# A change to a kernel

A Trainium2 kernel in raw Bass. Each change is traced through the code before it is run; then its result is given, and at the end why.

## The inputs

From the reference program:

~~~python
D_MODEL = 1024
BATCH = 1
SEQ = 256
DEPTH = 2
CHUNK = 64
Q_BLOCK = 128
ROPE_THETA = 500000.0
NORM_EPS = 1e-6
NEG_INF = -1e30
N_EVEN = (DEPTH + 1) // 2
N_ODD = DEPTH // 2
H_A = 8
Q_LORA = 256
KV_LORA = 128
NOPE_A = 64
ROPE_A = 32
V_A = 64
H_B = 8
DH_B = 64
ROT_B = DH_B // 4
H_IDX = 8
D_IDX = 32
ROT_IDX = D_IDX // 4
TOPK_MAX = 256
EVEN_SPLIT_SIZES = (Q_LORA, KV_LORA, ROPE_A, H_B * DH_B, H_B * DH_B, H_B * DH_B, H_IDX * D_IDX, D_IDX, H_IDX)
IN_EVEN = sum(EVEN_SPLIT_SIZES)
MIX_EVEN = H_A * V_A + H_B * DH_B
H_C = 8
DH_C = 64
ROT_C = DH_C // 4
IN_ODD = 3 * H_C * 2 * DH_C
MIX_ODD = H_C * 2 * DH_C
D_FF = 2816
N_EXP = 8
TOP_E = 2
D_FF_E = 3584
kernel_name = 'hybrid_mla_dsa_diffattn_moe_streaming'
_drawn_inputs = setup_inputs
def setup_inputs(seed: int = 0) -> dict:
    key = jax.random.key(seed)
    keys = jax.random.split(key, 32)
    kl = [keys[i] for i in range(32)]
    f32 = jnp.float32
    def w(i, shape, fan_in):
        return jax.random.normal(kl[i], shape, f32) * fan_in ** -0.5
    def gain(i, shape):
        return 1.0 + 0.02 * jax.random.normal(kl[i], shape, f32)
    E, O = N_EVEN, N_ODD
    return {
        'x': jax.random.normal(kl[0], (BATCH, SEQ, D_MODEL), f32),
        'ev_norm_mix': gain(1, (E, D_MODEL)),
        'ev_w_in': w(2, (E, D_MODEL, IN_EVEN), D_MODEL),
        'ev_g_q_lat': gain(3, (E, Q_LORA)),
        'ev_w_uq': w(4, (E, Q_LORA, H_A * (NOPE_A + ROPE_A)), Q_LORA),
        'ev_g_kv_lat': gain(5, (E, KV_LORA)),
        'ev_w_ukv': w(6, (E, KV_LORA, H_A * (NOPE_A + V_A)), KV_LORA),
        'ev_g_idx_k': gain(7, (E, D_IDX)),
        'ev_w_out': w(8, (E, MIX_EVEN, D_MODEL), MIX_EVEN),
        'ev_norm_ffn': gain(9, (E, D_MODEL)),
        'ev_w_gate': w(10, (E, D_MODEL, D_FF), D_MODEL),
        'ev_w_up': w(11, (E, D_MODEL, D_FF), D_MODEL),
        'ev_w_down': w(12, (E, D_FF, D_MODEL), D_FF),
        'od_norm_mix': gain(13, (O, D_MODEL)),
        'od_w_qkv': w(14, (O, D_MODEL, IN_ODD), D_MODEL),
        'od_lambda_q1': 0.1 * jax.random.normal(kl[15], (O, DH_C), f32),
        'od_lambda_k1': 0.1 * jax.random.normal(kl[16], (O, DH_C), f32),
        'od_lambda_q2': 0.1 * jax.random.normal(kl[17], (O, DH_C), f32),
        'od_lambda_k2': 0.1 * jax.random.normal(kl[18], (O, DH_C), f32),
        'od_g_sub': gain(19, (O, 2 * DH_C)),
        'od_w_out': w(20, (O, MIX_ODD, D_MODEL), MIX_ODD),
        'od_norm_ffn': gain(21, (O, D_MODEL)),
        'od_w_router': w(22, (O, D_MODEL, N_EXP), D_MODEL),
        'od_w_gate_e': w(23, (O, N_EXP, D_MODEL, D_FF_E), D_MODEL),
        'od_w_up_e': w(24, (O, N_EXP, D_MODEL, D_FF_E), D_MODEL),
        'od_w_down_e': w(25, (O, N_EXP, D_FF_E, D_MODEL), D_FF_E),
        'final_norm': gain(26, (D_MODEL,)),
    }
def setup_inputs(seed=0):
    import zlib
    import numpy as np
    out = dict(_drawn_inputs(seed))
    spreads = {}
    factors = {'ev_g_q_lat': 3.838,
     'od_norm_mix': 2.691,
     'final_norm': 22.131,
     'od_lambda_k1': 3.233,
     'od_lambda_k2': 5.143,
     'od_g_sub': 3.308,
     'od_norm_ffn': 3.071}
    for name, (base, spread) in spreads.items():
        noise = np.random.default_rng([zlib.crc32(name.encode()), seed]).standard_normal(out[name].shape)
        drawn = base * np.exp(spread * noise) if base else spread * noise
        out[name] = __import__('jax').numpy.asarray(drawn.astype(out[name].dtype))
    for name, factor in factors.items():
        out[name] = (out[name] * factor).astype(out[name].dtype)
    return out
~~~

## The kernel

This version passes the check below. Parts that the changes do not touch are left out, as marked.

~~~python
import math
from contextlib import ExitStack
import concourse.bass as bass
from concourse import mybir
ALU = mybir.AluOpType
ACT = mybir.ActivationFunctionType
AX = mybir.AxisListType
F32 = mybir.dt.float32
F32R = mybir.dt.float32r
I32 = mybir.dt.int32
U32 = mybir.dt.uint32
P = 128
S, D = 256, 1024
T = S // P
KC = D // P
EPS = 1e-6
# ... lines 17 to 19 left out
H = 8
NOPE, ROPE_A, V_A = 64, 32, 64
# ... lines 22 to 24 left out
D_FF, D_FF_E, N_EXP = 2816, 3584, 8
# ... lines 26 to 32 left out
RAW, HL = 7, 3
TW = 2048
# ... lines 35 to 40 left out
T_MOE = T_OUT1 + 4
AHEAD = 3
# ... lines 43 to 55 stand in the diff
def ffn_tiles(n):
# ... lines 57 to 66 left out
def job_tiles(n):
    if n == 0:
        return [0, 1], [2, 3], []
    b = 4 + 6 * (n - 1)
    if n < E_STEPS:
        return [b, b + 1], [b + 2, b + 3], [b + 4, b + 5]
    return [], [], [b, b + 1]
def trunk(nc, a):
    x_in, consts_in, rope_in, out = a["x"], a["consts"], a["rope"], a["out"]
    with ExitStack() as ctx:
        base = 16512
        limit = 229368
        def at(name, offset, shape, dt=F32):
            return nc.alloc_sbuf_tensor_at(name, shape, dt, offset=offset).ap()
        top = [base]
        def sb(name, shape, dt=F32):
            size = 4
            for n in shape[1:]:
                size *= n
            o = top[0]
            top[0] = (o + size + 31) // 32 * 32
            assert top[0] <= limit, (name, top[0])
            return at(name, o, shape, dt), o
        def sem(name):
            return ctx.enter_context(nc.semaphore(name))
        raw, _ = sb("raw", [P, RAW, TW])
        w_hi, _ = sb("w_hi", [P, HL, TW], F32R)
        w_lo, _ = sb("w_lo", [P, HL, TW], F32R)
        x, _ = sb("x_sb", [P, T, D])
        xt_hi, xt_at = sb("xt_hi", [P, KC, S], F32R)
        xt_lo, _ = sb("xt_lo", [P, KC, S], F32R)
        z, z_at = sb("z", [P, T, ZW])
        qa, qa_at = sb("qa", [P, T, H, NOPE + ROPE_A])
        ka, ka_at = sb("ka", [P, T, H, NOPE + ROPE_A])
        qk_t, qk_at = sb("qk_t", [P, 2, KC, S])
# ... lines 102 to 104 left out
        pt, _ = sb("pt", [P, 2, 2, P])
        cst, _ = sb("cst", [P, N_CONST])
        rope, _ = sb("rope_sb", [P, T, N_ROT])
        key_mask, _ = sb("key_mask", [P, T, S])
        gains, _ = sb("gains", [P, N_GAINS])
        stat, _ = sb("stat", [P, 96])
        sums, _ = sb("sums", [P, 64])
        peak, _ = sb("peak", [P, 4, 2])
# ... lines 113 to 120 stand in the diff
        lat_hi = at("lat_hi", qk_at, [P, 3, S], F32R)
        lat_lo = at("lat_lo", qk_at + 3072, [P, 3, S], F32R)
        qb_t = at("qb_t", xt_at + 4096, [P, 4, S])
        kb_t = at("kb_t", xt_at + 12288, [P, 4, S])
        ob_hi = at("ob_hi", qk_at, [P, 4, S], F32R)
# ... lines 126 to 138 left out
        xg_tok = at("xg_tok", xt_at + 8192, [P, D])
        zeros = at("zeros", qa_at, [P, D])
        gain_row = at("gain_row", idx_at, [P, D])
        y_hi = at("y_hi", qa_at, [P, D], F32R)
        y_lo = at("y_lo", qa_at + 4096, [P, D], F32R)
# ... lines 144 to 153 stand in the diff
        wr = at("wr", pr_at + 4096, [P, KC, N_EXP])
        wr_hi = at("wr_hi", pr_at + 4352, [P, KC, N_EXP], F32R)
        wr_lo = at("wr_lo", pr_at + 4608, [P, KC, N_EXP], F32R)
        final_gain = at("final_gain", pr_at, [P, D])
# ... lines 158 to 160 left out
        junk = at("junk", sc_at + 2048, [P, D])
        ident = cst[:, K_ID:K_ID + P]
        iota = cst[:, K_IOTA:K_IOTA + P]
        tri = cst[:, K_TRI:K_TRI + P]
        iota_e = cst[:, K_E:K_E + 8]
        ones, _ = sb("ones", [P, P])
        ones_r, _ = sb("ones_r", [P, P], F32R)
        tri_r, _ = sb("tri_r", [P, P], F32R)
        iota_1, _ = sb("iota_1", [P, P])
        chose_r, _ = sb("chose_r", [P, T, 8], F32R)
        hidden = [cst[:, K_HID:K_HID + P], cst[:, K_HID + P:K_HID + P + S]]
        B = [nc.alloc_psum_tensor(f"bank{i}", [P, 512], F32).ap() for i in range(8)]
# ... lines 173 to 179 left out
        tile_used = sem("tile_used")
# ... lines 181 to 183 left out
        squares = sem("squares")
        var_ready = sem("var_ready")
        root_ready = sem("root_ready")
# ... lines 187 to 190 left out
        inv_ready = sem("inv_ready")
# ... lines 192 to 194 left out
        o_t = sem("o_t")
        o_filled_hi = sem("o_filled_hi")
# ... lines 197 to 240 left out
        hi_gathered = sem("hi_gathered")
# ... lines 242 to 248 stand in the diff
        m_t = sem("m_t")
        m_thi = sem("m_thi")
        m_tlo = sem("m_tlo")
        sel_ready = sem("sel_ready")
# ... lines 253 to 255 left out
        sel_turned = sem("sel_turned")
        sel_t_ready = sem("sel_t_ready")
        y_hi_ready = sem("y_hi_ready")
        y_lo_ready = sem("y_lo_ready")
        scattered = sem("scattered")
        added = sem("added")
        late_landed = sem("late_landed")
        zeros_set = sem("zeros_set")
        rows_cleared = sem("rows_cleared")
        gain_row_landed = sem("gain_row_landed")
        rows_scaled = sem("rows_scaled")
# ... lines 267 to 273 stand in the diff
        w_in, w_out0, w_qkv, w_out1 = a["ev_w_in"][0], a["ev_w_out"][0], a["od_w_qkv"][0], a["od_w_out"][0]
# ... lines 275 to 318 left out
        def _(sp):
            sp.dma_start(x[:, :, :], x_in[0].rearrange("(b p) d -> p b d", p=P)).then_inc(x_landed, 16)
            for i, (chunks, width, src) in enumerate(PRE):
# ... lines 322 to 328 stand in the diff
                for n in range(E_STEPS + 1):
                    g, u, d = job_tiles(n)
                    srcs = [gate_w[:, 4 * k:4 * k + 4, 512 * n:512 * n + 512] for k in range(len(g))]
                    srcs += [up_w[:, 4 * k:4 * k + 4, 512 * n:512 * n + 512] for k in range(len(u))]
# ... lines 333 to 339 stand in the diff
                            s = (T_MOE + i) % RAW
                            sp.wait_ge(lo_ready, j * JOB + T_MOE + i - RAW + 1)
# ... lines 342 to 361 stand in the diff
        def _(act):
            act.dma_start(cst[:, :], consts_in).then_inc(cst_landed, 16)
            act.dma_start(gain_rows[G_MIX0:G_MIX0 + 8, :], a["ev_norm_mix"][0].rearrange("(c p) -> c p", p=P)).then_inc(mix_landed, 16)
            def hi_part(i, size=None):
                size = size_of[i] if size is None else size
                act.wait_ge(raw_landed[i % RAW], 16 * (i // RAW + 1))
                if i >= HL:
                    act.wait_ge(tile_used, i - HL + 1)
                act.activation(w_hi[:, i % HL, 0:size], raw[:, i % RAW, 0:size], ACT.Copy).then_inc(hi_ready, 1)
            def job_hi(j, i):
                g = T_MOE + i
                act.wait_ge(raw_landed[g % RAW], j * (16 * JOB // RAW) + 16 * (g // RAW + 1))
                act.wait_ge(tile_used, j * JOB + g - HL + 1)
                act.activation(w_hi[:, g % HL, :], raw[:, g % RAW, :], ACT.Copy).then_inc(hi_ready, 1)
            counts = {"squares": 0, "var": 0}
            def token_squares(col):
                for b in range(T):
                    if b:
                        act.wait_ge(squares, counts["squares"])
                    act.activation(junk, x[:, b], ACT.Square, scale=1.0 / 32, accum_out=stat[:, col + b:col + b + 1])\
                       .then_inc(squares, 1)
                    counts["squares"] += 1
            def root(c0, n):
                counts["var"] += 1
                act.wait_ge(var_ready, counts["var"])
                act.activation(stat[:, c0:c0 + n], stat[:, c0:c0 + n], ACT.Sqrt).then_inc(root_ready, 1)
# ... lines 388 to 675 left out
            for b in range(T):
                act.wait_ge(xn_split_lo, b + 1)
                act.activation(xn[:, b], xn[:, b], ACT.Copy, scale=stat[:, 6 + b:7 + b]).then_inc(rows_scaled, 1)
            act.wait_ge(chosen, 2)
            act.activation(moe_s[:, 32:34], moe_s[:, 32:34], ACT.Exp).then_inc(gate_exp, 1)
            def take_next(j):
                act.wait_ge(tile_used, j * JOB + T_MOE + job_tiles(E_STEPS - 1)[1][-1] + 1)
                for k in range(2):
# ... lines 684 to 694 stand in the diff
                        if i >= AHEAD:
                            job_hi(j, i)
                    if g:
                        act.wait_ge(tile_used, j * JOB + T_MOE + g[-1] + 1)
                        if n:
                            act.wait_ge(m_h, j * E_STEPS + n)
# ... lines 701 to 707 stand in the diff
                           .then_inc(m_thi, 1)
                    if n == E_STEPS:
                        job_hi(j, d[1])
# ... lines 711 to 729 stand in the diff
                    ("ev_norm_ffn", G_FFN0, 8), ("od_norm_mix", G_MIX1, 8), ("od_g_sub", G_SUB, 1),
# ... lines 731 to 734 left out
            pool.dma_start(g_idx, a["ev_g_idx_k"].to_broadcast([P, D_IDX])).then_inc(small_landed, 16)
            for k, name in enumerate(("od_lambda_q1", "od_lambda_k1", "od_lambda_q2", "od_lambda_k2")):
                pool.dma_start(lam_in[:, k], a[name].to_broadcast([P, DH])).then_inc(small_landed, 16)
            pool.memset(ones[:, :], 1.0).then_inc(ones_set, 1)
# ... lines 739 to 743 left out
            def rotate(qk, n):
# ... lines 745 to 755 left out
                pool.tensor_tensor(x1, x1, t2, ALU.subtract)
                pool.tensor_tensor(x2, x2, t1, ALU.add).then_inc(qk_roped, 1)
            rotate(z[:, :, Q_B:V_B].rearrange("p b (n d) -> p b n d", n=2 * H), 2 * H)
            pool.wait_ge(x_added, 1)
            pool.memset(zeros, 0.0).then_inc(zeros_set, 1)
# ... lines 761 to 766 stand in the diff
# ... lines 767 to 769 left out
            for n in range(2 * H):
# ... lines 771 to 773 left out
                pool.tensor_scalar(p_1, p_1, stat[:, COEF + n:COEF + n + 1], None, ALU.mult).then_inc(weighed, 1)
                pool.wait_ge(weighed, n + 1)
                pool.tensor_tensor(p_0, p_0, p_1, ALU.add).then_inc(mixed, 1)
# ... lines 777 to 782 left out
            pool.dma_start(final_gain[:, :], a["final_norm"].rearrange("(o d) -> o d", o=1).to_broadcast([P, D]))\
                .then_inc(late_landed, 16)
            pool.dma_start(gain_row, a["od_norm_ffn"].to_broadcast([P, D])).then_inc(gain_row_landed, 16)
            pool.wait_ge(rows_scaled, T)
            pool.wait_ge(rows_known, 1)
            pool.wait_ge(rows_cleared, 16 * COLS)
            for b in range(T):
# ... lines 790 to 795 stand in the diff
            def link(ins):
                steps[0] += 1
                ins.then_inc(v_step, 1)
                dve.wait_ge(v_step, steps[0])
            def lo_part(i):
                size = size_of[i]
                dve.wait_ge(hi_ready, i + 1)
                dve.tensor_tensor(w_lo[:, i % HL, 0:size], raw[:, i % RAW, 0:size], w_hi[:, i % HL, 0:size].bitcast(F32),
                                  ALU.subtract).then_inc(lo_ready, 1)
            def job_lo(j, i):
                g = T_MOE + i
                dve.wait_ge(hi_ready, j * JOB + g + 1)
                dve.tensor_tensor(w_lo[:, g % HL, :], raw[:, g % RAW, :], w_hi[:, g % HL, :].bitcast(F32), ALU.subtract)\
                   .then_inc(lo_ready, 1)
            counts = {"squares": 0, "root": 0, "chunks": 0, "inverse": 0}
            def inverse_root(c0, n, squared, scale=1.0):
                counts["squares"] += squared
                dve.wait_ge(squares, counts["squares"])
                dve.tensor_scalar(stat[:, c0:c0 + n], stat[:, c0:c0 + n], scale, EPS, ALU.mult, ALU.add).then_inc(var_ready, 1)
                counts["root"] += 1
                dve.wait_ge(root_ready, counts["root"])
                dve.reciprocal(stat[:, c0:c0 + n], stat[:, c0:c0 + n]).then_inc(inv_ready, 1)
                counts["inverse"] += 1
                dve.wait_ge(inv_ready, counts["inverse"])
# ... lines 820 to 1147 left out
            turn(18, 2, lambda g: turn_c(1, 0, g))
            head_norm(0, 2)
            turn(20, 2, lambda g: turn_c(1, 1, g))
            lo_part(T_OUT1)
            dve.wait_ge(rows_cleared, 16 * COLS)
            def beside_second(i):
                if i == 1:
                    qkv_unit(5)
                elif i == 2:
# ... lines 1157 to 1170 left out
            dve.tensor_scalar(iota_1, iota, 1.0, None, ALU.add).then_inc(iota_ready, 1)
            dve.wait_ge(wr_split, 4)
            dve.tensor_tensor(wr_lo[:, :, :], wr[:, :, :], wr_hi[:, :, :].bitcast(F32), ALU.subtract).then_inc(wr_split_lo, 1)
# ... lines 1174 to 1176 left out
            def gain_rows_of(b):
                dve.wait_ge(x_added, 6 + 2 * b)
                dve.tensor_tensor(xn[:, b], x[:, b], gain_row, ALU.mult).then_inc(rows_gained, 1)
            gain_rows_of(0)
            fill_block(0, lambda c: G_FFN1 + c)
# ... lines 1182 to 1193 stand in the diff
                    e = dve.tensor_tensor(xg_lo[:, 4 * k:4 * k + 4, :], B[1 + 2 * k].rearrange("p (c t) -> p c t", c=4),
                                          xg_hi[:, 4 * k:4 * k + 4, :].bitcast(F32), ALU.subtract)
                e.then_inc(xg_lo_ready, 1)
            def small(c, n=16):
                return moe_s[:, c:c + n]
# ... lines 1199 to 1208 stand in the diff
                link(dve.max(top[:, b], lg[:, b]))
                link(dve.max_index(top_i[:, b], top[:, b], lg[:, b]))
                link(dve.tensor_copy(pick[:, b], top_i[:, b, 0:2]))
                dve.tensor_scalar(pick_0[:, b], iota_e, pick[:, b, 0:1], None, ALU.is_equal)
                link(dve.tensor_scalar(tmp[:, b], iota_e, pick[:, b, 1:2], None, ALU.is_equal))
                dve.tensor_tensor(chose_r[:, b], pick_0[:, b], tmp[:, b], ALU.add).then_inc(chosen, 1)
# ... lines 1215 to 1220 left out
            chose = chose_r[:, :, :].bitcast(F32)
# ... lines 1222 to 1225 left out
            for b in range(T):
                one = dve.tensor_scalar(sel[:, b, :], iota_1, spot[:, b, 0:1], None, ALU.is_equal)
            one.then_inc(sel_ready, 1)
            for b in range(T):
                dve.wait_ge(xn_split, b + 1)
# ... lines 1231 to 1294 stand in the diff
                    if d:
                        dve.wait_ge(m_thi, j * E_STEPS + n)
# ... lines 1297 to 1342 stand in the diff
                pe.matmul(out_ap, l_hi, r_hi, start=first, stop=False)
                pe.matmul(out_ap, l_hi, r_lo, start=False, stop=False)
                return pe.matmul(out_ap, l_lo, r_hi, start=False, stop=last)
# ... lines 1346 to 1798 left out
            def gather_first(part, half):
# ... lines 1800 to 1803 left out
                m.then_inc(hi_gathered if part is xn_hi else gathered, 1)
            def turn_next(j):
                pe.wait_ge(x_rows_landed, j * 16 + 16)
                for half in range(2):
# ... lines 1808 to 1815 stand in the diff
            pe.wait_ge(sel_ready, 1)
# ... lines 1817 to 1819 left out
# ... lines 1820 to 1828 stand in the diff
                        pe.wait_ge(hi_ready, j * JOB + g + 1)
# ... lines 1830 to 1832 left out
                        pe.wait_ge(lo_ready, j * JOB + g + 1)
# ... lines 1834 to 1836 left out
                        m.then_inc(tile_used, 1)
                def turn_h(n):
# ... lines 1839 to 1846 stand in the diff
                pe.wait_ge(xg_lo_ready, j + 1)
                for n in range(E_STEPS + 1):
                    g, u, d = job_tiles(n)
                    if g:
# ... lines 1851 to 1858 stand in the diff
                        if n:
                            pe.wait_ge(m_h, j * E_STEPS + n)
# ... lines 1861 to 1866 stand in the diff
# ... lines 1867 to 1869 left out
                            pe.wait_ge(lo_ready, j * JOB + k + 1)
                            for c in range(4):
                                m = with_lo(B[5 + half][:, :], ht_hi[:, c, turned(n - 1)], lo_of(k, c, 512), n == E_STEPS and c == 3)
# ... lines 1873 to 1892 stand in the diff
# ... lines 1893 to 1919 left out
    return c, np.concatenate(r, axis=1).astype(np.float32)
# ... lines 1921 to 1936 left out
~~~

## The check

Each version is built for the chip and then run in the instruction-level simulator with its race detector on. The run must end, and the outputs must be finite and agree with the reference within bounds. A version can fail by a data race, a semaphore race, a deadlock, NaN or inf, wrong values, a read of memory that it has not written, or a refusal by the build. The simulator fills memory that was never written with NaN and refuses most reads of bytes that still belong to an earlier tile.

## Change 1, to the kernel above

~~~diff
--- before.py
+++ after.py
@@ -43,13 +43,15 @@
 E_STEPS = D_FF_E // 512
 JOB = 6 * E_STEPS
 MAX_OVER = 3
-COLS = N_EXP + MAX_OVER + 1
-SLOTS = COLS * P
+COLS = N_EXP + MAX_OVER
+SLOTS = (COLS + 1) * P
+EMPTY = COLS * P
+LAST = N_EXP - 1
 FILL_FFN, FILL_QKV, FILL_MOE = 8, 24, 40
 QKV_COLS = [0, 1024, 2048, 512, 1536, 2560]
 NEXT_X = 20
 assert JOB % RAW == 0 and JOB % HL == 0
-COEF, RECIP_1, HEAD_MS, LAM, NEG_LAM = 16, 32, 64, 80, 84
+COEF, RECIP_1, HEAD_MS, LAM, NEG_LAM, LAST_MS = 16, 32, 64, 80, 84, 88
 G_MIX0, G_QL, G_KV, G_FFN0, G_MIX1, G_SUB, G_FFN1, N_GAINS = 0, 8, 10, 11, 19, 27, 28, 36
 K_ID, K_IOTA, K_TRI, K_HID, K_E, N_CONST = 0, 128, 256, 384, 768, 776
 R_16, R_8, R_4, N_ROT = 0, 32, 48, 56
@@ -113,8 +115,9 @@
         recip, _ = sb("recip", [P, 8])
         top8, _ = sb("top8", [P, 8])
         over, _ = sb("over", [P, 5], I32)
-        rows, _ = sb("rows", [P, 2 * T], U32)
+        rows, _ = sb("rows", [P, 4 * T], U32)
         x_rows = nc.dram_tensor("x_rows", [SLOTS, D], F32, kind="Internal").ap()
+        y_rows = nc.dram_tensor("y_rows", [SLOTS, D], F32, kind="Internal").ap()
         xn = at("xn", z_at + 16384, [P, T, D])
         sg = at("sg", z_at, [P, T, 512])
         hh = at("hh", z_at + 4096, [P, T, 512])
@@ -144,10 +147,9 @@
         sel = at("sel", qa_at + 8192, [P, T, P], F32R)
         sel_t = at("sel_t", qa_at + 9216, [P, S], F32R)
         ident_r = at("ident_r", qa_at + 10240, [P, P], F32R)
-        place = at("place", qa_at + 10752, [P, T, COLS])
-        gate = at("gate", qa_at + 10752 + 96, [P, T, COLS])
-        place_now = at("place_now", qa_at + 10944, [P, T])
-        gate_now = at("gate_now", qa_at + 10976, [P, T])
+        y = at("y", qa_at, [P, D])
+        y_got = at("y_got", qk_at, [P, 2 * T, D])
+        gained = at("gained", xt_at + 8192, [P, 512])
         moe_s = at("moe_s", pr_at + 4928, [P, 240])
         top_i = at("top_i", pr_at + 4864, [P, T, 8], U32)
         over_s = at("over_s", sc_at + 1024, [P, 144])
@@ -242,7 +244,11 @@
         rows_gained = sem("rows_gained")
         gate_exp = sem("gate_exp")
         places = sem("places")
-        place_copied = sem("place_copied")
+        y_out = sem("y_out")
+        y_stored = sem("y_stored")
+        y_rows_known = sem("y_rows_known")
+        y_got_landed = sem("y_got_landed")
+        rows_all_stored = sem("rows_all_stored")
         routed = sem("routed")
         m_silu = sem("m_silu")
         m_h = sem("m_h")
@@ -267,7 +273,9 @@
         rows_known = sem("rows_known")
         rows_sent = sem("rows_sent")
         x_rows_landed = sem("x_rows_landed")
+        half_gained = sem("half_gained")
         done = sem("done")
+        done_1 = sem("done_1")
         stored = sem("stored")
         def col_tile(w, half, c0, width):
             return w.rearrange("(c p) f -> p c f", p=P)[:, 4 * half:4 * half + 4, c0:c0 + width]
@@ -322,7 +330,7 @@
                 if i >= RAW:
                     sp.wait_ge(lo_ready, i - RAW + 1)
                 sp.dma_start(slot(raw, i % RAW, chunks, width), src).then_inc(raw_landed[i % RAW], 16)
-            def load(j, e, wanted):
+            def load(j, e, wanted, last=False):
                 gate_w = a["od_w_gate_e"][0, bass.ds(e, 1)].rearrange("o (c p) f -> p (o c) f", p=P)
                 up_w = a["od_w_up_e"][0, bass.ds(e, 1)].rearrange("o (c p) f -> p (o c) f", p=P)
                 down_w = a["od_w_down_e"][0, bass.ds(e, 1)].rearrange("o (c p) f -> p (o c) f", p=P)
@@ -333,7 +341,7 @@
                     srcs += [down_w[:, 4 * n - 4:4 * n, 512 * k:512 * k + 512] for k in range(len(d))]
                     for i, src in zip(g + u + d, srcs):
                         if i in wanted:
-                            if i == NEXT_X:
+                            if i == NEXT_X and not last:
                                 sp.wait_ge(rows_sent, 16 * 2 * T)
                                 sp.wait_ge(gathered, j * 2 + 2)
                                 sp.dma_start(xg_tok, x_rows[bass.ds((j + 1) * P, P)]).then_inc(x_rows_landed, 16)
@@ -342,20 +350,20 @@
                             sp.dma_start(slot(raw, s, 4, 512), src).then_inc(raw_landed[s], 16)
             head, rest = range(2), range(2, JOB)
             load(0, 0, head)
-            with sp.Fori(0, N_EXP - 1) as j:
+            with sp.Fori(0, LAST - 1) as j:
                 load(j, j, rest)
                 load(j + 1, j + 1, head)
-            load(N_EXP - 1, N_EXP - 1, rest)
-            sp.wait_ge(routed, 1)
+            load(LAST - 1, LAST - 1, rest)
+            sp.wait_ge(routed, 2)
             n_over = sp.value_load(over[0:1, 0:1], min_val=0, max_val=MAX_OVER)
-            load(N_EXP, sp.value_load(over[0:1, 1:2], min_val=0, max_val=N_EXP - 1), head)
+            load(LAST, sp.value_load(over[0:1, 1:2], min_val=0, max_val=N_EXP - 1), head)
             with sp.If(n_over > 0):
                 with sp.Fori(0, n_over) as i:
-                    load(i + N_EXP, sp.value_load(over[0:1, bass.ds(i + 1, 1)], min_val=0, max_val=N_EXP - 1), rest)
-                    load(i + (N_EXP + 1), sp.value_load(over[0:1, bass.ds(i + 2, 1)], min_val=0, max_val=N_EXP - 1), head)
-            load(n_over + N_EXP, 0, range(2, AHEAD))
+                    load(i + LAST, sp.value_load(over[0:1, bass.ds(i + 1, 1)], min_val=0, max_val=N_EXP - 1), rest)
+                    load(i + N_EXP, sp.value_load(over[0:1, bass.ds(i + 2, 1)], min_val=0, max_val=N_EXP - 1), head)
+            load(n_over + LAST, LAST, rest, last=True)
             for b in range(T):
-                sp.wait_ge(done, b + 1)
+                sp.wait_ge(done if b == 0 else done_1, 2 - b)
                 sp.dma_start(out[0].rearrange("(b p) d -> b p d", p=P)[b], x[:, b]).then_inc(stored, 16)
             sp.wait_ge(stored, 16 * T)
         @block.scalar
@@ -684,11 +692,7 @@
                     act.wait_ge(gathered, j * 2 + 2 + k + 1)
                     act.activation(xg_hi[:, 4 * k:4 * k + 4, :], B[1 + 2 * k].rearrange("p (c t) -> p c t", c=4), ACT.Copy)\
                        .then_inc(xg_hi_ready, 1)
-            def take_turned(j):
-                act.wait_ge(sel_turned, j + 1)
-                act.activation(sel_t[:, :], B[7][:, 0:S], ACT.Copy).then_inc(sel_t_ready, 1)
-            take_turned(0)
-            def job(j):
+            def job(j, last=False):
                 for n in range(E_STEPS + 1):
                     g, u, d = job_tiles(n)
                     for i in g + u:
@@ -701,7 +705,8 @@
                         act.activation(sg[:, 0], B[0][:, :], ACT.Silu).then_inc(m_silu, 1)
                     if n == E_STEPS:
                         job_hi(j, d[0])
-                        take_next(j)
+                        if not last:
+                            take_next(j)
                     if d:
                         act.wait_ge(m_t, j * E_STEPS + n)
                         act.activation(ht_hi[:, :, turned(n - 1)], B[4].rearrange("p (c t) -> p c t", c=4), ACT.Copy)\
@@ -711,19 +716,42 @@
                     elif d:
                         for i in d:
                             job_hi(j, i)
+                    if last and n == 4:
+                        act.wait_ge(sel_turned, 1)
+                        act.activation(sel_t[:, :], B[7][:, 0:S], ACT.Copy).then_inc(sel_t_ready, 1)
+            def leave(j):
+                act.wait_ge(y_stored, j * 16 + 16)
                 for i in range(AHEAD):
                     if i:
                         act.wait_ge(tile_used, j * JOB + T_MOE + JOB - 2 + i)
-                        act.activation(y_hi[:, 512 * (i - 1):512 * i], B[4 + i][:, :], ACT.Copy).then_inc(y_hi_ready, 1)
+                        act.activation(y[:, 512 * (i - 1):512 * i], B[4 + i][:, :], ACT.Copy).then_inc(y_out, 1)
                     job_hi(j + 1, i)
-                take_turned(j + 1)
+                act.wait_ge(y_out, j * 2 + 4)
+                act.dma_start(y_rows[bass.ds(j * P, P)], y).then_inc(y_stored, 16)
             act.wait_ge(routed, 1)
             n_over = act.value_load(over[0:1, 0:1], min_val=0, max_val=MAX_OVER)
-            with act.Fori(0, n_over + N_EXP) as j:
+            with act.Fori(0, n_over + LAST) as j:
                 job(j)
-            act.wait_ge(added, n_over * 4 + 4 * N_EXP + 1)
-            token_squares(14)
-            root(14, 2)
+                leave(j)
+            end = n_over + LAST
+            job(end, last=True)
+            act.activation(stat[:, 92:93], ones[:, 0:1], ACT.Sqrt)
+            act.wait_ge(y_stored, end * 16 + 16)
+            for k in range(2):
+                act.wait_ge(tile_used, end * JOB + T_MOE + JOB - 1 + k)
+                act.activation(y_hi[:, 512 * k:512 * k + 512], B[5 + k][:, :], ACT.Copy).then_inc(y_hi_ready, 1)
+            for k in range(4):
+                b, half = k % 2, k // 2
+                act.wait_ge(added, k + 1)
+                if half:
+                    act.wait_ge(squares, counts["squares"] - 1)
+                act.activation(junk[:, 512 * b:512 * b + 512], x[:, b, 512 * half:512 * half + 512], ACT.Square, scale=1.0 / 32,
+                               accum_out=stat[:, LAST_MS + k:LAST_MS + k + 1]).then_inc(squares, 1)
+                counts["squares"] += 1
+            root(LAST_MS, 2)
+            act.wait_ge(inv_ready, 9)
+            act.wait_ge(half_gained, 1)
+            act.activation(x[:, 0, 0:512], gained, ACT.Copy, scale=stat[:, LAST_MS:LAST_MS + 1]).then_inc(done, 1)
         @block.gpsimd
         def _(pool):
             gain_names = [("ev_g_q_lat", G_QL, 2), ("ev_g_kv_lat", G_KV, 1),
@@ -761,6 +789,7 @@
             pool.wait_ge(zeros_set, 1)
             for k in range(COLS):
                 pool.dma_start(x_rows[k * P:k * P + P], zeros).then_inc(rows_cleared, 16)
+            pool.dma_start(y_rows[EMPTY:EMPTY + 1], zeros[0:1]).then_inc(y_stored, 16)
             def rotate_unit(k):
                 c0 = QKV_COLS[k]
                 pool.wait_ge(unit_out[11 + k], 2)
@@ -790,6 +819,14 @@
                 for k in range(2):
                     pool.indirect_dma_start(x_rows, bass.IndirectOffsetOnAxis(ap=rows[:, 2 * b + k:2 * b + k + 1], axis=0), xn[:, b], None)\
                         .then_inc(rows_sent, 16)
+            pool.wait_ge(y_rows_known, 1)
+            n_over = pool.value_load(over[0:1, 0:1], min_val=0, max_val=MAX_OVER)
+            pool.wait_ge(y_stored, n_over * 16 + 16 * (LAST + 1))
+            pool.memset(gained[:, 0:1], 0.0).then_inc(rows_all_stored, 1)
+            pool.wait_ge(rows_all_stored, 1)
+            for k in range(2 * T):
+                pool.indirect_dma_start(y_got[:, k], None, y_rows, bass.IndirectOffsetOnAxis(ap=rows[:, 2 * T + k:2 * T + k + 1], axis=0))\
+                    .then_inc(y_got_landed, 16)
         @block.vector
         def _(dve):
             steps = [0]
@@ -1182,12 +1219,6 @@
             add_out(1, 1)
             gain_rows_of(1)
             fill_block(1, lambda c: G_FFN1 + c)
-            def select(j):
-                dve.tensor_copy(place_now[:, :], place[:, :, bass.ds(j, 1)].rearrange("p b o -> p (b o)")).then_inc(place_copied, 1)
-                dve.wait_ge(place_copied, j)
-                for b in range(T):
-                    e = dve.tensor_scalar(sel[:, b, :], iota, place_now[:, b:b + 1], None, ALU.is_equal)
-                e.then_inc(sel_ready, 1)
             def take_next(j):
                 for k in range(2):
                     dve.wait_ge(xg_hi_ready, j * 2 + 2 + k + 1)
@@ -1199,10 +1230,9 @@
             def pair(c):
                 return small(c).rearrange("p (b e) -> p b e", b=T)
             lg, top, gap, pick = pair(0), pair(16), small(32, 2), small(40, 4).rearrange("p (b k) -> p b k", b=T)
-            chose, mix, tmp, spot, pick_0 = pair(48), pair(64), pair(80), pair(96), pair(184)
-            cnt, ov, cum, rank, number = (small(c, 8) for c in (112, 120, 128, 136, 168))
+            tmp, spot, pick_0 = pair(80), pair(96), pair(184)
+            ov, cum, rank, number, last_at = (small(c, 8) for c in (120, 128, 136, 168, 176))
             this, over_e = (over_s[:, c:c + 24].rearrange("p (o e) -> p o e", o=MAX_OVER) for c in (0, 24))
-            over_place, over_gate = (over_s[:, c:c + 48].rearrange("p (b o e) -> p b o e", b=T, o=MAX_OVER) for c in (48, 96))
             def two_best(b):
                 dve.wait_ge(logits, b + 1)
                 link(dve.tensor_copy(lg[:, b], B[b][:, 0:8]))
@@ -1231,64 +1261,77 @@
                 dve.scalar_tensor_tensor(xn_lo[:, b], xn[:, b], stat[:, 6 + b:7 + b], xn_hi[:, b].bitcast(F32),
                                          ALU.mult, ALU.subtract).then_inc(xn_split_lo, 1)
             dve.wait_ge(counted, 1)
-            link(dve.tensor_copy(cnt, B[5][:, 0:8]))
+            link(dve.tensor_scalar(ov, B[5][:, 0:8], float(P), None, ALU.is_gt))
+            link(dve.tensor_tensor_scan(cum, ones[:, 0:8], ov, 0.0, ALU.mult, ALU.add))
+            dve.tensor_copy(over[:, 0:1], cum[:, 7:8]).then_inc(routed, 1)
             for b in range(T):
                 link(dve.scalar_tensor_tensor(spot[:, b], B[6 + b][:, 0:8], 1.0, chose[:, b], ALU.add, ALU.mult))
-            link(dve.tensor_scalar(ov, cnt, float(P), None, ALU.is_gt))
-            link(dve.tensor_tensor_scan(cum, ones[:, 0:8], ov, 0.0, ALU.mult, ALU.add))
-            link(dve.tensor_tensor(rank, cum, ov, ALU.mult))
-            link(dve.memset(number, 0.0))
-            dve.tensor_copy(number[:, 0:1], cum[:, 7:8])
-            for o in range(MAX_OVER):
-                one = dve.tensor_scalar(this[:, o], rank, float(o + 1), None, ALU.is_equal)
-            link(one)
-            link(dve.tensor_tensor(over_e, this, iota_e.unsqueeze(1).to_broadcast([P, MAX_OVER, 8]), ALU.mult))
-            link(dve.tensor_reduce(number[:, 1:1 + MAX_OVER], over_e, AX.X, ALU.add))
-            dve.tensor_copy(over[:, :], number[:, 0:5]).then_inc(routed, 1)
+            dve.wait_ge(routed, 1)
+            n_over = dve.value_load(over[0:1, 0:1], min_val=0, max_val=MAX_OVER)
             for k in range(2):
                 dve.wait_ge(gathered, k + 1)
                 one = dve.tensor_copy(xg_lo[:, 4 * k:4 * k + 4, :], B[2 * k].rearrange("p (c t) -> p c t", c=4))
             one.then_inc(xg_lo_ready, 1)
             job_lo(0, 2)
-            link(dve.memset(place[:, :, :], -1.0))
-            link(dve.memset(gate[:, :, :], 0.0))
-            link(dve.tensor_scalar(place[:, :, 0:8], spot, -1.0, None, ALU.add))
-            dve.wait_ge(gate_exp, 1)
-            link(dve.tensor_scalar(small(34, 2), gap, 1.0, None, ALU.add))
-            link(dve.reciprocal(small(36, 2), small(34, 2)))
-            for b in range(T):
-                link(dve.scalar_tensor_tensor(mix[:, b], tmp[:, b], moe_s[:, 32 + b:33 + b], pick_0[:, b], ALU.mult, ALU.add))
-                link(dve.tensor_scalar(mix[:, b], mix[:, b], moe_s[:, 36 + b:37 + b], None, ALU.mult))
-            dve.tensor_copy(gate[:, :, 0:8], mix)
-            for b in range(T):
-                dve.tensor_tensor(over_place[:, b], this, spot[:, b].unsqueeze(1).to_broadcast([P, MAX_OVER, 8]), ALU.mult)
-                one = dve.tensor_tensor(over_gate[:, b], this, mix[:, b].unsqueeze(1).to_broadcast([P, MAX_OVER, 8]), ALU.mult)
+            link(dve.tensor_tensor(rank, cum, ov, ALU.mult))
+            for o in range(MAX_OVER):
+                one = dve.tensor_scalar(this[:, o], rank, float(o + 1), None, ALU.is_equal)
             link(one)
-            dve.tensor_reduce(place[:, :, N_EXP:N_EXP + MAX_OVER], over_place, AX.X, ALU.add)
-            link(dve.tensor_reduce(gate[:, :, N_EXP:N_EXP + MAX_OVER], over_gate, AX.X, ALU.add))
-            link(dve.tensor_scalar(place[:, :, N_EXP:N_EXP + MAX_OVER], place[:, :, N_EXP:N_EXP + MAX_OVER], -1.0 - P, None, ALU.add))
+            link(dve.tensor_tensor(over_e, this, iota_e.unsqueeze(1).to_broadcast([P, MAX_OVER, 8]), ALU.mult))
+            dve.memset(number[:, MAX_OVER:MAX_OVER + 1], 0.0)
+            dve.tensor_reduce(number[:, 0:MAX_OVER], over_e, AX.X, ALU.add)
+            link(dve.tensor_scalar(last_at[:, 0:MAX_OVER + 1], iota[:, 0:MAX_OVER + 1], cum[:, 7:8], float(LAST), ALU.is_equal, ALU.mult))
+            dve.tensor_tensor(over[:, 1:MAX_OVER + 2], number[:, 0:MAX_OVER + 1], last_at[:, 0:MAX_OVER + 1], ALU.add).then_inc(routed, 1)
             first_row, moved = small(144, 8), small(152, 8)
             row_of, moved_of = pair(200), over_s[:, 0:16].rearrange("p (b e) -> p b e", b=T)
             row_at = small(216, 2 * T)
-            dve.tensor_scalar(first_row, iota_e, float(P), -1.0, ALU.mult, ALU.add)
-            link(dve.tensor_tensor(moved, rank, iota_e, ALU.subtract))
-            link(dve.tensor_scalar(moved, moved, float(P), float((N_EXP - 2) * P), ALU.mult, ALU.add))
+            link(dve.tensor_scalar(first_row, iota_e, float(P), -1.0, ALU.mult, ALU.add))
+            link(dve.scalar_tensor_tensor(first_row[:, LAST:N_EXP], cum[:, 7:8], float(P), first_row[:, LAST:N_EXP], ALU.mult, ALU.add))
+            link(dve.scalar_tensor_tensor(moved, rank, float(P), first_row, ALU.mult, ALU.subtract))
             for b in range(T):
-                dve.scalar_tensor_tensor(moved_of[:, b], spot[:, b], float(P), moved, ALU.is_gt, ALU.mult)
-                link(dve.tensor_tensor(row_of[:, b], spot[:, b], first_row, ALU.add))
+                dve.tensor_tensor(row_of[:, b], spot[:, b], first_row, ALU.add)
+            link(dve.tensor_scalar(moved, moved, float((N_EXP - 3) * P - 1), None, ALU.add))
+            for b in range(T):
+                one = dve.scalar_tensor_tensor(moved_of[:, b], spot[:, b], float(P), moved, ALU.is_gt, ALU.mult)
+            link(one)
             link(dve.tensor_tensor(row_of, row_of, moved_of, ALU.add))
-            for b in range(T):
-                for k, one in enumerate((pick_0, tmp)):
-                    link(dve.tensor_tensor_reduce(moved_of[:, b], one[:, b], row_of[:, b], 1.0, 0.0, ALU.mult, ALU.add,
-                                                  row_at[:, 2 * b + k:2 * b + k + 1]))
-            dve.tensor_copy(rows[:, :], row_at).then_inc(rows_known, 1)
-            dve.wait_ge(routed, 1)
-            dve.engine_nop().then_inc(added, 1)
-            def job(j):
+            def pick_rows():
+                for b in range(T):
+                    for k, one in enumerate((pick_0, tmp)):
+                        link(dve.tensor_tensor_reduce(moved_of[:, b], one[:, b], row_of[:, b], 1.0, 0.0, ALU.mult, ALU.add,
+                                                      row_at[:, 2 * b + k:2 * b + k + 1]))
+            pick_rows()
+            dve.tensor_copy(rows[:, 0:2 * T], row_at).then_inc(rows_known, 1)
+            def rows_to_add():
+                spot_7, row_7 = spot[:, :, LAST], row_of[:, :, LAST]
+                absent = small(112, 2)
+                link(dve.tensor_scalar(absent, row_7, -1.0, float(EMPTY), ALU.mult, ALU.add))
+                link(dve.scalar_tensor_tensor(absent, spot_7, float(P), absent, ALU.is_le, ALU.mult))
+                link(dve.tensor_tensor(row_7, row_7, absent, ALU.add))
+                pick_rows()
+                dve.tensor_copy(rows[:, 2 * T:4 * T], row_at).then_inc(y_rows_known, 1)
+            gate_0, gate_1, gate_7, part_7 = (small(c, 2) for c in (36, 38, 44, 46))
+            def gates():
+                dve.wait_ge(gate_exp, 1)
+                link(dve.tensor_scalar(small(34, 2), gap, 1.0, None, ALU.add))
+                link(dve.reciprocal(gate_0, small(34, 2)))
+                link(dve.tensor_tensor(gate_1, gate_0, gap, ALU.mult))
+                dve.tensor_tensor(gate_7, gate_0, pick_0[:, :, LAST], ALU.mult)
+                link(dve.tensor_tensor(part_7, gate_1, tmp[:, :, LAST], ALU.mult))
+                link(dve.tensor_tensor(gate_7, gate_7, part_7, ALU.add))
+            def select_last():
+                for b in range(T):
+                    one = dve.tensor_scalar(sel[:, b, :], iota_1, spot[:, b, LAST:N_EXP], None, ALU.is_equal)
+                one.then_inc(sel_ready, 1)
+            def add_rows(b, k):
+                dve.wait_ge(y_got_landed, 16 * 2 * T)
+                link(dve.scalar_tensor_tensor(x[:, b], y_got[:, 2 * b + k], small(36 + 2 * k + b, 1), x[:, b], ALU.mult, ALU.add))
+            def job(j, last=False):
+                early = job_tiles(1)[0][0]
                 for n in range(E_STEPS + 1):
                     g, u, d = job_tiles(n)
                     for i in g + u:
-                        if i >= AHEAD:
+                        if i >= AHEAD and i != early:
                             job_lo(j, i)
                     if n == E_STEPS:
                         job_lo(j, d[0])
@@ -1297,46 +1340,63 @@
                         dve.tensor_tensor(ht_lo[:, :, turned(n - 1)], B[4].rearrange("p (c t) -> p c t", c=4),
                                           ht_hi[:, :, turned(n - 1)].bitcast(F32), ALU.subtract).then_inc(m_tlo, 1)
                     if n == E_STEPS:
-                        take_next(j)
+                        if not last:
+                            take_next(j)
                         job_lo(j, d[1])
                     elif d:
                         for i in d:
                             job_lo(j, i)
+                    if n == 0:
+                        job_lo(j, early)
                     if g:
                         dve.wait_ge(tile_used, j * JOB + T_MOE + u[-1] + 1)
                         dve.wait_ge(m_silu, j * E_STEPS + n + 1)
                         if n:
                             dve.wait_ge(m_t, j * E_STEPS + n)
                         dve.tensor_tensor(hh[:, 0], sg[:, 0], B[2][:, :], ALU.mult).then_inc(m_h, 1)
-                    if n == 3:
-                        dve.wait_ge(sel_turned, j + 1)
-                        dve.tensor_copy(gate_now[:, :], gate[:, :, bass.ds(j, 1)].rearrange("p b o -> p (b o)"))
-                        select(j + 1)
-                for k in range(2):
-                    dve.wait_ge(y_hi_ready, j * 2 + k + 1)
-                    dve.tensor_tensor(y_lo[:, 512 * k:512 * k + 512], B[5 + k][:, :],
-                                      y_hi[:, 512 * k:512 * k + 512].bitcast(F32), ALU.subtract).then_inc(y_lo_ready, 1)
-                    if k == 0:
-                        job_lo(j + 1, 0)
-                for k in range(4):
-                    b, half = k % 2, k // 2
-                    part = x[:, b, 512 * half:512 * half + 512]
-                    dve.wait_ge(scattered, j * 4 + k + 1)
-                    if k == 0:
-                        dve.wait_ge(added, j * 4 + 1)
-                    dve.scalar_tensor_tensor(part, B[SCATTER_BANKS[k]][:, :], gate_now[:, b:b + 1], part, ALU.mult, ALU.add)\
-                       .then_inc(added, 1)
-                    if k == 0:
-                        job_lo(j + 1, 1)
-                job_lo(j + 1, 2)
-            n_over = dve.value_load(over[0:1, 0:1], min_val=0, max_val=MAX_OVER)
-            with dve.Fori(0, n_over + N_EXP) as j:
+                    if last:
+                        if n == 0:
+                            rows_to_add()
+                        elif n == 1:
+                            select_last()
+                        elif n == 2:
+                            gates()
+                        elif n < 7:
+                            add_rows(*divmod(n - 3, 2))
+            dve.engine_nop().then_inc(y_out, 2)
+            with dve.Fori(0, n_over + LAST) as j:
                 job(j)
-            inverse_root(14, 2, 2)
+                for i in range(AHEAD):
+                    job_lo(j + 1, i)
+            job(n_over + LAST, last=True)
             dve.wait_ge(late_landed, 32)
-            for b in range(T):
-                dve.scalar_tensor_tensor(x[:, b], x[:, b], stat[:, 14 + b:15 + b], final_gain[:, :], ALU.mult, ALU.mult)\
-                   .then_inc(done, 1)
+            def add_scattered(k):
+                b, half = k % 2, k // 2
+                part = x[:, b, 512 * half:512 * half + 512]
+                dve.wait_ge(scattered, k + 1)
+                dve.scalar_tensor_tensor(part, B[SCATTER_BANKS[k]][:, :], gate_7[:, b:b + 1], part, ALU.mult, ALU.add).then_inc(added, 1)
+            for k in range(2):
+                dve.wait_ge(y_hi_ready, k + 1)
+                dve.tensor_tensor(y_lo[:, 512 * k:512 * k + 512], B[5 + k][:, :],
+                                  y_hi[:, 512 * k:512 * k + 512].bitcast(F32), ALU.subtract).then_inc(y_lo_ready, 1)
+                if k == 0:
+                    add_scattered(0)
+            for k in range(1, 4):
+                add_scattered(k)
+            dve.wait_ge(added, 4)
+            dve.tensor_tensor(gained, x[:, 0, 0:512], final_gain[:, 0:512], ALU.mult).then_inc(half_gained, 1)
+            counts["squares"] += 4
+            dve.wait_ge(squares, counts["squares"])
+            mean = stat[:, LAST_MS:LAST_MS + 2]
+            dve.scalar_tensor_tensor(mean, mean, EPS, stat[:, LAST_MS + 2:LAST_MS + 4], ALU.add, ALU.add).then_inc(var_ready, 1)
+            counts["root"] += 1
+            dve.wait_ge(root_ready, counts["root"])
+            dve.reciprocal(mean, mean).then_inc(inv_ready, 1)
+            counts["inverse"] += 1
+            dve.wait_ge(inv_ready, counts["inverse"])
+            dve.scalar_tensor_tensor(x[:, 0, 512:], x[:, 0, 512:], stat[:, LAST_MS:LAST_MS + 1], final_gain[:, 512:], ALU.mult, ALU.mult)\
+               .then_inc(done, 1)
+            dve.scalar_tensor_tensor(x[:, 1], x[:, 1], stat[:, LAST_MS + 1:LAST_MS + 2], final_gain, ALU.mult, ALU.mult).then_inc(done_1, 1)
         @block.tensor
         def _(pe):
             def three(out_ap, l_hi, l_lo, r_hi, r_lo, first, last):
@@ -1808,8 +1868,8 @@
                     for c in range(4 * half, 4 * half + 4):
                         m = pe.transpose(B[1 + 2 * half][:, (c % 4) * P:(c % 4 + 1) * P], xg_tok[:, c * P:c * P + P], ident)
                     m.then_inc(gathered, 1)
-            def turn_sel(j):
-                pe.wait_ge(sel_ready, j + 1)
+            def turn_sel():
+                pe.wait_ge(sel_ready, 2)
                 for b in range(T):
                     m = pe.matmul(B[7][:, b * P:b * P + P], sel[:, b, :], ident_r[:, :], start=True, stop=True)
                 m.then_inc(sel_turned, 1)
@@ -1820,9 +1880,7 @@
             pe.wait_ge(xn_split_lo, 2)
             for half in range(2):
                 gather_first(xn_lo, half)
-            pe.wait_ge(routed, 1)
-            turn_sel(0)
-            def job(j):
+            def job(j, last=False):
                 def products(tiles, bank):
                     for k, i in enumerate(tiles):
                         g = T_MOE + i
@@ -1839,8 +1897,6 @@
                     pe.wait_ge(m_h, j * E_STEPS + n + 1)
                     if n:
                         pe.wait_ge(m_tlo, j * E_STEPS + n)
-                    else:
-                        pe.wait_ge(added, j * 4 + 1)
                     for c in range(4):
                         m = pe.transpose(B[4][:, c * P:c * P + P], hh[:, 0, c * P:c * P + P], ident)
                     m.then_inc(m_t, 1)
@@ -1851,8 +1907,10 @@
                         if n:
                             pe.wait_ge(m_silu, j * E_STEPS + n)
                         products(g, 0)
-                    if n == 5:
+                    if n == 5 and not last:
                         turn_next(j)
+                    if n == 3 and last:
+                        turn_sel()
                     if d and n < E_STEPS:
                         turn_h(n - 1)
                     if u:
@@ -1861,6 +1919,8 @@
                         products(u, 2)
                     if d:
                         pe.wait_ge(m_tlo, j * E_STEPS + n)
+                        if n == 1:
+                            pe.wait_ge(y_out, j * 2 + 2)
                         for half, i in enumerate(d):
                             k = T_MOE + i
                             pe.wait_ge(hi_ready, j * JOB + k + 1)
@@ -1873,20 +1933,20 @@
                             m.then_inc(tile_used, 1)
                             if n == E_STEPS - 1 and half == 0:
                                 turn_h(n)
-                pe.wait_ge(sel_t_ready, j + 1)
-                for k in range(4):
-                    b, half = k % 2, k // 2
-                    pe.wait_ge(y_lo_ready, j * 2 + half + 1)
-                    for part in (y_hi, y_lo):
-                        m = pe.matmul(B[SCATTER_BANKS[k]][:, :], sel_t[:, b * P:b * P + P], part[:, 512 * half:512 * half + 512],
-                                      start=(part is y_hi), stop=(part is y_lo))
-                    m.then_inc(scattered, 1)
-                pe.wait_ge(added, j * 4 + 2)
-                turn_sel(j + 1)
             pe.wait_ge(xg_hi_ready, 2)
+            pe.wait_ge(routed, 1)
             n_over = pe.value_load(over[0:1, 0:1], min_val=0, max_val=MAX_OVER)
-            with pe.Fori(0, n_over + N_EXP) as j:
+            with pe.Fori(0, n_over + LAST) as j:
                 job(j)
+            job(n_over + LAST, last=True)
+            pe.wait_ge(sel_t_ready, 1)
+            for k in range(4):
+                b, half = k % 2, k // 2
+                pe.wait_ge(y_lo_ready, half + 1)
+                for part in (y_hi, y_lo):
+                    m = pe.matmul(B[SCATTER_BANKS[k]][:, :], sel_t[:, b * P:b * P + P], part[:, 512 * half:512 * half + 512],
+                                  start=(part is y_hi), stop=(part is y_lo))
+                m.then_inc(scattered, 1)
     return nc
 SCATTER_BANKS = [7, 4, 5, 6]
 def turn_bank(g):
~~~

### Trace

1. Hunks in order.
- Constants: `COLS` 12 to 11, `SLOTS` stays 12*128 = 1536, `EMPTY` = 1408, `LAST` = 7, `LAST_MS` = 88.
- Tiles: `rows` doubles, DRAM `y_rows` is new; `y` at `qa_at`, `y_got` at `qk_at`, `gained` at `xt_at + 8192`; place and gate tables go.
- Semaphores: `y_out`, `y_stored`, `y_rows_known`, `y_got_landed`, `rows_all_stored`, `half_gained`, `done_1` are new.
- SP: expert 7 is always the last job, overflow jobs come before it.
- ACT: `leave(j)` copies banks 5 and 6 to `y` and stores it; the last job scatters; new final norm.
- Pool: clears row `EMPTY` of `y_rows`, gathers four row sets into `y_got`.
- DVE: routing arithmetic, gates, `add_rows`, final norm.
- PE: one `turn_sel`, one scatter, `y_out` wait before banks 5 and 6.

2. SP job order. `Fori(0, 6)` loads rest of j = 0..5 and head of 1..6; then rest of 6 and head of job 7 with expert `over[1]`. With n_over = 0, `over[1]` must be 7; with n_over = 3, iteration i = 2 reads `over[3]` and `over[4]`, the latter 7. DVE gives `over[1 + i] = number[i] + last_at[i]`, where `last_at[i]` is 7 exactly at i = cum7. `number[3]` is memset to 0, and `iota` starts at 0 since `iota_1` adds 1. So n_over = 3 gives `over[4]` = 7 at index 4 of 5. SP waits `routed` 2, after both writes; the other three early readers use `over[0]`, written before `routed` 1. Sound.

3. Row arithmetic. `first_row[e]` = 128e - 1, plus 128*cum7 for e = 7. Base row is spot + first_row: expert 7 with n_over = 2 and spot 1 gives 895 + 256 + 1 = 1152 = 9*128, its job 9. An overflow adds 128*rank - first_row + (5*128 - 1): spot 129, rank 1 gives 129 + 128 + 639 = 896 = 7*128, the first overflow job. The largest job is 10, rows below 1408, all inside the 11 cleared blocks of `x_rows`. The twelfth, uncleared, block is never loaded. `first_row` is read for `row_of` only after its last link.

4. Combining. `rows_to_add` changes only column 7 of `row_of`: for spot <= 128 the row becomes 1408, the zero row; a spot above 128 keeps its overflow row. `sel` compares `spot[...,7]` with 1..128, so the overflow tokens of expert 7 are not scattered again. `y_got[:, 2b+k]` is filled by `rows[4 + 2b + k]` and scaled by column 36 + 2k + b: gate_0 at 36, 37 and gate_1 at 38, 39. gate_0 = 1/(1+e) and gate_1 = e/(1+e), as the removed `mix` had. Columns 36-39, 44-47, 112-113 and 176-183 do not meet live ones (pick is 40-43, pick_0 is 184). Each gathered data row was stored by a `leave`, 128 whole rows a job. Values agree.

5. `y_stored`: can different increments meet a wait? `leave(0)` waits 16; ACT has issued nothing, so only Pool's `EMPTY` DMA can supply it. `leave(1)` waits 32, all that can exist then. The last ACT wait, `end * 16 + 16`, and Pool's `n_over * 16 + 128` are the same full total. Each therefore means every store landed, as the Trainium skill's page on DMA asks of a completion count.

6. `y_out`. The DVE nop gives 2, each `leave` 2. PE in job 0 at n = 1 waits 2; ACT's first copies need tile 41 of job 0, which PE uses later, so only the nop meets it. Job 1 waits 4, both copies of job 0; job `end` waits 2*end + 2. Banks 5 and 6 are thus read before being rewritten. The nop also stands after DVE's reads of `B[5]` and `B[6 + b]`. ACT waits 4 at `leave(0)` before the DMA reads `y`, so both copies are done. Closed.

7. Lo order. `early` is 4. DVE now does lo 3, lo 4, then hh of n = 0. Does lo 4 stall? It needs ACT's hi 4, which follows Silu of n = 0, needing tiles 0 and 1 only, and tile 1 used. PE reaches those with lo 0 and 1. No cycle, and the indices stay ascending, so SP's `lo_ready` counts hold. The three tiles ahead are made in the loop by ACT `leave` and DVE; the last job makes no further set.

8. Bank 4 lost `added`. `turn_h(0)` of job j+1 rewrites B[4]; its last readers in job j are counted by `m_tlo`, waited at n = 7 by PE before its down products. Bank 7: spot was read before `sel_ready` 2, and ACT copies B[7] before `sel_t_ready`, ahead of scatter k = 0. Scatter banks 5 and 6 (k = 2, 3) wait `y_lo_ready` 2, after both readers of each. No collision.

9. Deadlock in the last job. DVE at n = 3 waits `y_got_landed` 64; Pool needs `y_rows_known` (DVE n = 0) and stores issued before ACT enters this job. PE at n = 3 waits `sel_ready` 2 (DVE n = 1); ACT at n = 4 waits that turn. At the tail DVE makes y_lo 0, PE scatters 0, DVE adds it, then y_lo 1: no wait reaches forward.

10. Norm tail. Squares k = 0..3 fill columns 88..91, and columns 0 + 2 and 1 + 3 pair by block. `junk` half 0 is reused at k = 2 after base + 1 squares: ordered. `done` takes one from ACT and one from DVE and SP waits 2; `done_1` covers block 1. `inv_ready` 9 assumes eight earlier inversions; most of the calls lie in left-out lines.

11. `gained` lies on `xg_tok`. Pool's memset comes after all stores, hence after job `end - 1`'s turns; the DVE write follows `y_got_landed`. `y` versus `y_hi`: ACT waits all of `y_stored`. `y_got` fills exactly qk_t's 16,384 bytes; aliases in left-out lines cannot be checked. `rows` grows from 16 to 32 bytes within the same 32-byte rounding.

12. `zeros` at `qa_at` now also feeds the `EMPTY` DMA, which `rows_cleared` no longer counts. DVE waits `rows_cleared` before `beside_second`, then may write `qa` bytes; the same page says two DMAs are not ordered by their queue. The printed writers of bytes 0-8191 are `y`, `y_hi`, `y_lo`: the first waits `y_stored` 16, and the others follow. `sel` starts at 8192. A writer in left-out lines would be a race; none is printed.

13. Weighing. No certain fault was found. What remains is the literal 9, hidden users of `qa` after `rows_cleared` and hidden aliases of `qk_at`. The riskiest new access is the gather into `y_got` from `y_rows`, closed by `pool.wait_ge(y_stored, n_over * 16 + 16 * (LAST + 1))`. The forecast is a pass, with a race on `zeros` as the main alternative.

Verdict before the run: it passes the check (chance of passing: 66 in 100).

### Result

The version failed with a data race.

~~~text
RaceCondition: Single-core race (core 0)
WRITE(oc_hi_84) without proper synchronization with prior op READ(zeros_96) that updates y_stored to 16, but this WRITE only waited on y_stored >= 0. The prior op is SDMA packets on SWDGE queue 0 (qPoolDynamic) engines 0,1,2,3,4,5,6,7,8,9,10,11,12,13,14,15 (#23 on engine 0).
Prior Instruction I-2688 :  PL DMACopy out=[dt.float32@y_rows_set+1441792:[[64, 16], [1, 1], [1, 64]]] in=[dt.float32@zeros_96_set:[[1024, 1], [64, 16], [1, 64]]] queue=qPoolDynamic mode=Copy oob_is_err=True cce_op=AluOpType.bypass single_packet=False ant_dge_precooked=False  update:S[y_stored]+=16
Current Instruction I-1894 : ACT Activation wait:S[o_t]>=5 out=[dt.float32r@oc_hi_84_set:[[1024, 128], [256, 4], [1, 128]]] in=[dt.float32@bank1_set:[[512, 128], [1, 512]], 0, dt.float32@gains_66_set+27:[[36, 128], [1, 1]], 0] func=ActivationFunctionType.Copy  update:S[o_filled_hi]++1
~~~

## Trying a fix

Step 12 found this fault. `READ(zeros_96)` is the new `EMPTY` DMA with its `y_stored` 16; the hidden writer it feared is `oc_hi_84`, reached with `o_t` 5 and `y_stored` 0. Waiting on Pool before the clears puts this read before every `rows_cleared` increment.

~~~diff
--- before.py
+++ after.py
@@ -788,7 +788,8 @@
             pool.memset(zeros, 0.0).then_inc(zeros_set, 1)
             pool.wait_ge(zeros_set, 1)
+            pool.dma_start(y_rows[EMPTY:EMPTY + 1], zeros[0:1]).then_inc(y_stored, 16)
+            pool.wait_ge(y_stored, 16)
             for k in range(COLS):
                 pool.dma_start(x_rows[k * P:k * P + P], zeros).then_inc(rows_cleared, 16)
-            pool.dma_start(y_rows[EMPTY:EMPTY + 1], zeros[0:1]).then_inc(y_stored, 16)
             def rotate_unit(k):
                 c0 = QKV_COLS[k]
~~~

Pool issues the clears only after the `EMPTY` DMA has landed, so a wait for `16 * COLS` also covers its read of `zeros`. The wait depends on that DMA alone, and `leave(0)` adds to `y_stored` only after its own wait for 16, so neither a deadlock nor a semaphore race appears. Totals stay equal. What remains is a fault that this one hid: the literal in `act.wait_ge(inv_ready, 9)` or a left-out alias of `qk_at`. A pass is likelier than not. Chance of passing: 77 in 100.

The patched version stopped with an error in the simulator.

~~~text
RuntimeError: Attempt to update semaphore #197 y_stored but it's being used by a software dma
~~~

### A second try, on top of the first

The first try named the cause rightly, but the run stops in the simulator at another fault. This message reveals a second slip of the change, which the race hid: `y_stored`, semaphore 197, is raised by two kinds of DMA. The `EMPTY` DMA is issued by Pool, so it is a software DMA; the store in `leave(j)` is issued by ACT, so it is a hardware one. The simulator refuses an update from another source on a semaphore that a software DMA uses. A repair can give the Pool DMA a semaphore of its own and take its 16 out of every count on `y_stored`: `j * 16 + 16` in `leave`, `end * 16 + 16`, and Pool's `16 * (LAST + 1)`. Borrowing `rows_cleared` would change the totals on which its waits rest.

~~~diff
--- before.py
+++ after.py
@@ -247,4 +247,5 @@
         y_out = sem("y_out")
         y_stored = sem("y_stored")
+        empty_cleared = sem("empty_cleared")
         y_rows_known = sem("y_rows_known")
         y_got_landed = sem("y_got_landed")
@@ -721,5 +722,5 @@
                         act.activation(sel_t[:, :], B[7][:, 0:S], ACT.Copy).then_inc(sel_t_ready, 1)
             def leave(j):
-                act.wait_ge(y_stored, j * 16 + 16)
+                act.wait_ge(y_stored, j * 16)
                 for i in range(AHEAD):
                     if i:
@@ -737,5 +738,5 @@
             job(end, last=True)
             act.activation(stat[:, 92:93], ones[:, 0:1], ACT.Sqrt)
-            act.wait_ge(y_stored, end * 16 + 16)
+            act.wait_ge(y_stored, end * 16)
             for k in range(2):
                 act.wait_ge(tile_used, end * JOB + T_MOE + JOB - 1 + k)
@@ -788,6 +789,6 @@
             pool.memset(zeros, 0.0).then_inc(zeros_set, 1)
             pool.wait_ge(zeros_set, 1)
-            pool.dma_start(y_rows[EMPTY:EMPTY + 1], zeros[0:1]).then_inc(y_stored, 16)
-            pool.wait_ge(y_stored, 16)
+            pool.dma_start(y_rows[EMPTY:EMPTY + 1], zeros[0:1]).then_inc(empty_cleared, 16)
+            pool.wait_ge(empty_cleared, 16)
             for k in range(COLS):
                 pool.dma_start(x_rows[k * P:k * P + P], zeros).then_inc(rows_cleared, 16)
@@ -823,5 +824,5 @@
             pool.wait_ge(y_rows_known, 1)
             n_over = pool.value_load(over[0:1, 0:1], min_val=0, max_val=MAX_OVER)
-            pool.wait_ge(y_stored, n_over * 16 + 16 * (LAST + 1))
+            pool.wait_ge(y_stored, n_over * 16 + 16 * LAST)
             pool.memset(gained[:, 0:1], 0.0).then_inc(rows_all_stored, 1)
             pool.wait_ge(rows_all_stored, 1)
~~~

`y_stored` is now raised by ACT alone, and its waits count 0 before the first store, then 16 for each store issued, and `16 * end` at the tail, equal to Pool's total. Pool itself orders the `EMPTY` row before the gather and before the clears. One more semaphore fits if few are hidden. A later fault may still show, in the literal 9 or a left-out alias of `qk_at`; a pass remains likelier. Chance of passing: 77 in 100.

The patched version passed the check.

The pass confirms both repairs together. The first try ran the moved `EMPTY` DMA without `empty_cleared` and stopped at the second fault, and `empty_cleared` was not tried without the move. The patched version was not run on a chip. The patch cures the faults, giving up the overlap of the `EMPTY` DMA with the clears and with Pool's following work. A DVE wait on `empty_cleared` beside the one on `rows_cleared` would be a narrower place. A semaphore of its own for the Pool DMA is one repair, not the only one that the printed code allows: an `EMPTY` DMA issued by ACT or SP would also keep `y_stored` free of software DMAs. That was not run.

## Why change 1 failed

The deciding rule for the race is on the Trainium skill's DMA page: a DMA is known to be complete when its full completion count has arrived. A wait that counts only DMAs issued before it says nothing about its read, so the engine write over `zeros` was not ordered after that read. Before the change every printed read of `zeros` was counted by `rows_cleared`, so one wait for the full total covered them all. The path from that wait to ACT's write lies in lines that are not printed; the pass supports it.

The second fault has a rule of its own. The simulator refused an update of `y_stored` because a software DMA uses that semaphore. The message does not name the updater, but the only other printed one is the hardware DMA of `leave`. The refusal came although every count on the semaphore was right.

A chip could, through the race, put nonzero data into the row meant to be zero, which is added for the tokens that expert 7 takes in its last job; the time between the DMA and the reuse may make it rare.

The trace in hindsight. Step 12 found the hazard and weighed it too lightly. It noted that a writer in left-out lines would be a race, then rested on "none is printed", and step 13 ranked the race below a pass. Step 13 also called the gather into `y_got` the riskiest new access, while the fault lay in the new read of `zeros`.

The printed waits pointed the other way. `dve.wait_ge(rows_cleared, 16 * COLS)` stands before `beside_second`, long before the expert jobs, and Pool waits separately for the same count before its row scatter. DVE's early wait is best explained by an early reuse of the `zeros` bytes, and the new reader had no share in it. That was enough to forecast a race as likely without seeing the name `oc_hi`.

Step 12 also says that `rows_cleared` "no longer counts" this DMA; it is new and was never counted.

Step 5 checked the totals of `y_stored` and got them right, but did not ask which kinds of DMA raise it: Pool's is a software DMA and ACT's a hardware one. The first try kept that mix, and so met the second fault; the patched version separates the two.

To carry over. When a change adds a DMA that reads a tile whose bytes are reused later, check that the reuse waits for its completion, in the same count, in another one or through a chain of waits; an existing wait on that tile's other readers is evidence that a reuse exists. Check also which kind of DMA raises each semaphore, and give a software DMA one that no hardware DMA updates.
